# A change to a kernel

A Trainium2 kernel in Tile. Each change is traced through the code before it is run; then its result is given, and at the end why.

## The inputs

From the reference program:

~~~python
D_MODEL = 1024
BATCH = 1
SEQ = 1024
DEPTH = 1
D_MIX = D_MODEL
ML_HEADS = 4
ML_DH = 96
ML_W = ML_HEADS * ML_DH
ML_CHUNK = 64
ML_CONV = 4
SB_HEADS = 6
SB_DH = 64
SB_W = SB_HEADS * SB_DH
SB_BLOCK = 128
S5_GROUP_CH = 16
S5_W = D_MIX - ML_W - SB_W
S5_GROUPS = S5_W // S5_GROUP_CH
S5_STATE = 64
S5_DT_MIN = 1e-3
S5_DT_MAX = 1e-1
D_FF = 2816
FFN_CONV = 3
EPS = 1e-6
IN_WIDTHS = (2 * ML_W, ML_W, ML_W, 2 * ML_HEADS, SB_W, SB_W, SB_W, S5_W)
N_IN = 4 * ML_W + 2 * ML_HEADS + 3 * SB_W + S5_W
kernel_name = 'hymba_style_mlstm_stickbreak_s5_hybrid'
_first_inputs = setup_inputs
_narrow_inputs = setup_inputs
~~~

The reference program's inputs, by name, type and shape:

~~~text
x: float32 [1, 1024, 1024]
norm_mix_g: float32 [1, 1024]
w_in: float32 [1, 1024, 2952]
ml_conv_w: float32 [1, 4, 768]
ml_conv_b: float32 [1, 768]
ml_gate_b: float32 [1, 8]
ml_out_g: float32 [1, 4, 96]
sb_q_g: float32 [1, 64]
sb_k_g: float32 [1, 64]
sb_out_g: float32 [1, 6, 64]
s5_a_re: float32 [1, 16, 64]
s5_a_im: float32 [1, 16, 64]
s5_log_dt: float32 [1, 16]
s5_b_re: float32 [1, 16, 64, 16]
s5_b_im: float32 [1, 16, 64, 16]
s5_c_re: float32 [1, 16, 16, 64]
s5_c_im: float32 [1, 16, 16, 64]
s5_d: float32 [1, 16, 16]
s5_glu_w: float32 [1, 256, 256]
s5_glu_b: float32 [1, 256]
s5_out_g: float32 [1, 256]
w_out: float32 [1, 1024, 1024]
norm_ffn_g: float32 [1, 1024]
ffn_w_up: float32 [1, 1024, 5632]
ffn_conv_w: float32 [1, 3, 2816]
ffn_w_down: float32 [1, 2816, 1024]
~~~

## The kernel

This version passes the check below. Parts that the changes do not touch are left out, as marked.

~~~python
from contextlib import ExitStack
import numpy as np
import concourse.bacc as bacc
import concourse.bass as bass
import concourse.tile as tile
from concourse import mybir
from concourse.bass_utils import run_bass_kernel_spmd
F32 = mybir.dt.float32
F32R = mybir.dt.float32r
BF16 = mybir.dt.bfloat16
I32 = mybir.dt.int32
AF = mybir.ActivationFunctionType
ALU = mybir.AluOpType
AX = mybir.AxisListType
PSUM = bass.MemoryType.PSUM
DRAM = bass.MemoryType.DRAM
P = 128
T = 1024
NT = T // P
D = 1024
KD = D // P
EPS = 1e-6
NEG = -1e30
MLH, MLD = 4, 96
SBH, SBD = 6, 64
S5G, S5H, S5P = 16, 16, 64
CH = 8
NCH = T // CH
FF = 2816
NF = FF // P
FG = 2
O_QK, O_V, O_O, O_IF, O_SQ, O_SK, O_SV, O_U = 0, 768, 1152, 1536, 1544, 1928, 2312, 2696
# ... lines 33 to 40 left out
NPRM = _n
# ... lines 42 to 49 left out
NP5 = _n
CST = {}
# ... lines 52 to 58 left out
class Kernel:
# ... lines 60 to 63 left out
    def pool(self, name, bufs=1, side=None, space=None):
        st = ExitStack()
        self.open.append(st)
        kw = {} if space is None else {"space": space}
        p = st.enter_context(self.tc.tile_pool(name=name, bufs=bufs, side=side, **kw))
        return st, p
    def tt(self, out, a, b, op, eng=None):
        (eng or self.nc.vector).tensor_tensor(out=out, in0=a, in1=b, op=op)
    def mul(self, out, a, b, eng=None):
        self.tt(out, a, b, ALU.mult, eng)
    def add(self, out, a, b, eng=None):
        self.tt(out, a, b, ALU.add, eng)
    def sub(self, out, a, b, eng=None):
        self.tt(out, a, b, ALU.subtract, eng)
    def ts(self, out, a, s1, op0, s2=None, op1=None, eng=None):
        kw = {} if op1 is None else {"op1": op1}
        (eng or self.nc.vector).tensor_scalar(out=out, in0=a, scalar1=s1, scalar2=s2, op0=op0, **kw)
    def stt(self, out, a, s, b, op0, op1):
        self.nc.vector.scalar_tensor_tensor(out=out, in0=a, scalar=s, in1=b, op0=op0, op1=op1)
    def act(self, out, a, f, bias=None, scale=None):
        kw = {}
        if bias is not None:
            kw["bias"] = bias
        if scale is not None:
            kw["scale"] = scale
        self.nc.scalar.activation(out=out, in_=a, func=f, **kw)
    def rsqrt(self, y, ss, v, t, mean, eps):
        self.ts(v, ss, mean, ALU.mult, eps, ALU.add)
        self.act(t, v, AF.Ln)
        self.act(y, t, AF.Exp, scale=-0.5)
# ... lines 94 to 122 stand in the diff
                    ((src[k][0][:, tsl], src[k][1][:, tsl]), (group[kp][0][:, csl], group[kp][1][:, csl]))
                )
            self.mm3(ps[:, :N], pairs)
            evict(t, ps[:, :N])
    def feat_pairs(self, group, m, half, src, ks=range(KD)):
        pairs = []
        hs = slice(half * 512, half * 512 + 512)
        for k in ks:
            kp, k2 = divmod(k, 2)
            csl = slice(k2 * 256 + m * P, k2 * 256 + (m + 1) * P)
            pairs.append(
                ((group[kp][0][:, csl], group[kp][1][:, csl]), (src[k][0][:, hs], src[k][1][:, hs]))
            )
        return pairs
    def feat_major(self, group, src, evict):
        for m in range(2):
            for half in range(2):
                ps = self.pj.tile([P, 512], F32, tag="pj", name="pj")
                self.mm3(ps, self.feat_pairs(group, m, half, src))
                evict(m, half, ps)
    def rstd_rows(self, S, col, R, tmp_pool, mean, dtag="rs_d"):
        nc = self.nc
        ps = self.tr.tile([P, 512], F32, tag="tr", name="tr")
        for t in range(NT):
            nc.tensor.matmul(out=ps[:, t:t + 1], lhsT=S[:, t * P:(t + 1) * P], rhs=self.ones[:, 0:1], start=True, stop=True)
        v = tmp_pool.tile([P, NT], F32, tag="rs_v", name="rs_v")
        t_ = tmp_pool.tile([P, NT], F32, tag="rs_t", name="rs_t")
        self.rsqrt(col, ps[:, :NT], v, t_, mean, EPS)
        dg = tmp_pool.tile([P, NT, P], F32, tag=dtag, name="rs_d")
        for t in range(NT):
            self.ts(dg[:, t, :], self.ident, col[:, t:t + 1], ALU.mult)
        for half in range(2):
            ps = self.tr.tile([P, 512], F32, tag="tr", name="tr")
            nc.tensor.matmul(out=ps, lhsT=self.ones, rhs=dg[:, half * 4:half * 4 + 4, :], start=True, stop=True)
            nc.scalar.copy(out=R[:, half * 512:half * 512 + 512], in_=ps)
    def run(self, upto="all"):
        nc, a = self.nc, self.a
        L, Rt = "left", "right"
        st_c, cp = self.pool("const", side=L)
        st_w, self.wp = self.pool("wst", side=L)
        st_h, hp = self.pool("hT", side=L)
# ... lines 164 to 171 stand in the diff
        prm = cp.tile([P, NPRM], F32, name="prm")
        self.prm = lambda n: prm[:, PRM[n][0]:PRM[n][1]]
        C = lambda n: cst[:, CST[n][0]:CST[n][1]]
        self.ident, self.flip, self.last, self.triu = C("ident"), C("flip"), C("last"), C("triu")
        self.delta = C("delta")
        self.ones = cp.tile([P, P], F32, name="ones")
        nc.vector.memset(self.ones, 1.0)
        self.identb = cp.tile([P, P], BF16, name="identb")
        self.sbmask = cp.tile([P, P], BF16, name="sbmask")
        self.mlmask = cp.tile([P, P], BF16, name="mlmask")
        self.R = cp.tile([P, T], F32, name="R")
# ... lines 183 to 191 stand in the diff
        self.ts(self.qg8, self.prm("qg"), SBD ** -0.5, ALU.mult)
        for k in range(KD):
            xk = xp.tile([P, T], F32, tag="xk", name="xk", bufs=3)
            nc.sync.dma_start(out=xk, in_=a["xT"][k])
            if k % 2 == 0:
# ... lines 197 to 213 stand in the diff
                pool, tag = (self.pj, "pj") if m == 0 else (self.pz, "pz")
                ups[m, half] = pool.tile([P, 512], F32, tag=tag, name="ups")
        for k in range(KD):
            for m in range(2):
                for half in range(2):
# ... lines 219 to 257 stand in the diff
            for t in range(NT):
                self.tap(f"sbv{t}", sbv[t])
            self.tap("gz", self.gz.rearrange("p a b -> p (a b)"))
            return
        st_e.close()
        st_s, self.sp = self.pool("sb", side=Rt)
        for p in range(3):
            self.sb_pair(p, zp)
        self.sb_norm()
        st_s.close()
        if upto == "sb":
            for t in range(NT):
                self.tap(f"sbv{t}", sbv[t])
            return
        st_z.close()
        st_v, vp = self.pool("vo", side=Rt)
        st_m, mp = self.pool("ml", side=Rt)
        st_q, qp = self.pool("mlq", side=Rt)
        self.ml_qk(mp, qp)
        st_q.close()
        st_g, gp = self.pool("mlg", side=Rt)
# ... lines 279 to 297 left out
    def mixed(self, st_h, st_v, st_k, hm):
# ... lines 299 to 302 left out
        def parts(k, cols, src, gain):
            hi, lo = mix[k]
            self.act(hi[:, cols], src, AF.Copy, scale=gain)
            self.stt(lo[:, cols], src, gain, hi[:, cols].bitcast(F32), ALU.mult, ALU.subtract)
        for k in range(6):
            src = hm if k < 3 else self.sbv
            gain = self.prm("mlg" if k < 3 else "sbg")[:, k % 3:k % 3 + 1]
            for half in range(2):
                ps = self.tr.tile([P, 512], F32, tag="tr", name="tr")
# ... lines 312 to 318 left out
        st_x2, xp = self.pool("x2", side="right")
        self.x2 = [xp.tile([P, T], F32, name=f"x2_{k}") for k in range(KD)]
        self.g2 = [(xp.tile([P, T], F32R, name=f"gh{k}"), xp.tile([P, T], F32R, name=f"gl{k}")) for k in range(KD)]
        st_y, yp = self.pool("x2t", side="right")
        S = yp.tile([P, T], F32, name="S2")
        gf = self.prm("gffn")
        for p in range(4):
            g = self.wgroup(a["w_out"][p])
            def evict(m, half, ps):
                n = 2 * p + m
                hs = slice(half * 512, half * 512 + 512)
                res = self.wp.tile([P, 512], F32, tag="wr", name="wr", bufs=4)
# ... lines 331 to 333 left out
                hi, lo = self.g2[n]
# ... lines 335 to 338 left out
                else:
                    sq = yp.tile([P, 512], F32, tag="sq2", name="sq2", bufs=2)
# ... lines 341 to 346 left out
    def ffn(self):
# ... lines 348 to 353 left out
        R = self.R
# ... lines 355 to 358 left out
        def up(f):
# ... lines 360 to 375 left out
            hi = fp.tile([P, T], F32R, tag="ah", name="ah", bufs=2 * FG)
            lo = fp.tile([P, T], F32R, tag="al", name="al", bufs=2 * FG)
# ... lines 378 to 380 left out
        def wdown(f):
            hi = fp.tile([P, D], F32R, tag="dh", name="dh", bufs=FG + 1)
            lo = fp.tile([P, D], F32R, tag="dl", name="dl", bufs=FG + 1)
            for half in range(2):
                hs = slice(half * 512, half * 512 + 512)
                raw = self.wp.tile([P, 512], F32, tag="wr", name="wr", bufs=4)
# ... lines 387 to 390 left out
        def down(acts, ws, last):
            for n in range(KD):
                for half in range(2):
                    hs = slice(half * 512, half * 512 + 512)
                    ps = pd.tile([P, 512], F32, tag="pd", name="pd")
                    ns = slice(n * P, (n + 1) * P)
# ... lines 397 to 401 left out
        for f in range(NF):
            acts.append(up(f))
            ws.append(wdown(f))
# ... lines 405 to 407 left out
            if len(acts) == FG:
                pend, acts, ws = (acts, ws), [], []
        down(*pend, True)
    def ml_qk(self, mp, qp):
        nc = self.nc
        self.qk = [mp.tile([MLD, T], F32, name=f"qk{h}") for h in range(8)]
# ... lines 414 to 420 stand in the diff
                if half == 0:
                    raws[m2] = qp.tile([P, T + 3], F32, tag="raw", name="raw", bufs=2)
                    nc.vector.memset(raws[m2][:, 0:3], 0.0)
                raw = raws[m2]
                self.mul(raw[:, 3 + half * 512:3 + half * 512 + 512], ps, self.R[:, half * 512:half * 512 + 512])
                if half == 0:
                    return
                acc = qp.tile([P, T], F32, tag="cacc", name="cacc", bufs=2)
                self.ts(acc, raw[:, 0:T], cw[:, m, 0:1], ALU.mult, cb[:, m:m + 1], ALU.add)
                for i in range(1, 4):
                    self.stt(acc, raw[:, i:i + T], cw[:, m, i:i + 1], acc, ALU.mult, ALU.add)
                self.act(acc, acc, AF.Silu)
                f = m * P
                while f < (m + 1) * P:
                    h, d = divmod(f, MLD)
# ... lines 436 to 438 left out
            self.feat_major(g, self.hT, evict)
    def ml_gates(self, mp, gp):
        nc = self.nc
        sm = lambda n: mp.tile([P, NT, MLH], F32, name=n)
# ... lines 443 to 446 left out
        self.act(l, l, AF.Exp, scale=-1.0)
# ... lines 448 to 452 left out
        ps = self.tr.tile([P, 512], F32, tag="tr", name="tr")
# ... lines 454 to 456 left out
        for n, src in (("lfr", lf), ("itr", it)):
            rows[n] = gp.tile([MLH, T], F32, name=n)
            for half in range(2):
                ps = self.tr.tile([P, 512], F32, tag="tr", name="tr")
# ... lines 461 to 466 left out
        ps = self.tr.tile([P, 512], F32, tag="tr", name="tr")
# ... lines 468 to 471 left out
        ps = self.tr.tile([P, 512], F32, tag="tr", name="tr")
        nc.tensor.matmul(out=ps[:, 0:32], lhsT=self.last, rhs=flat(m), start=True, stop=True)
        nc.vector.tensor_copy(out=flat(ml), in_=ps[:, 0:32])
        ps = self.tr.tile([P, 512], F32, tag="tr", name="tr")
# ... lines 476 to 487 left out
        self.act(self.em, m, AF.Exp, scale=-1.0)
# ... lines 489 to 498 left out
            ps = self.tr.tile([P, 512], F32, tag="tr", name="tr")
# ... lines 500 to 507 left out
    def ml_vo(self, vp):
        nc = self.nc
        self.vt = [vp.tile([P, MLH, MLD + 1], F32, name=f"vt{c}") for c in range(NT)]
        self.sg = [vp.tile([P, MLH * MLD], F32, name=f"sg{c}") for c in range(NT)]
        ncol = vp.tile([P, NT], F32, name="ncol")
        self.ts(ncol, self.col, -1.0, ALU.mult)
        for c in range(NT):
            nc.vector.memset(self.vt[c][:, :, MLD:MLD + 1], 1.0)
        def put(p):
            def f(t, ps):
                o0, vcols = 0, (256, 128, 0)[p]
                lo = 256 * p
                if vcols:
                    hh, d = divmod(lo, MLD)
                    at = 0
                    while at < vcols:
                        hh, d = divmod(lo + at, MLD)
                        n = min(MLD - d, vcols - at)
                        self.act(self.vt[t][:, hh, d:d + n], ps[:, at:at + n], AF.Copy, scale=self.col[:, t:t + 1])
                        at += n
                if vcols < 256:
                    n = 256 - vcols
                    o0 = (0, 0, 128)[p]
                    sg = self.sg[t][:, o0:o0 + n]
                    self.act(sg, ps[:, vcols:256], AF.Exp, scale=ncol[:, t:t + 1])
                    self.ts(sg, sg, 1.0, ALU.add)
# ... lines 534 to 540 stand in the diff
        W = MLD + 1
        Cst = None
        ld = MLH * MLD
        for c in range(NT):
            tsl = slice(c * P, (c + 1) * P)
            q = [self.qk[h][:, tsl] for h in range(4)]
# ... lines 547 to 550 left out
            pe = self.pz.tile([P, MLH, P], F32, tag="pz", name="pz")
            nc.tensor.matmul(out=pe, lhsT=self.al[:, c, :], rhs=rb, start=True, stop=False)
            nc.tensor.matmul(out=pe, lhsT=self.identb, rhs=self.mlmask.unsqueeze(1).broadcast_to([P, MLH, P]), start=False, stop=True)
            E = mp.tile([P, MLH, P], F32, tag="E", name="E", bufs=2)
            self.act(E, pe, AF.Exp)
            pss = self.pz.tile([P, MLH, P], F32, tag="pz", name="pz")
            for h in range(4):
                nc.tensor.matmul(out=pss[:, h, :], lhsT=k[h], rhs=q[h], start=True, stop=True)
            self.mul(E, pss, E)
            pn = self.pv.tile([P, 512], F32, tag="pv", name="pv")
            pnv = pn[:, 0:MLH * W].rearrange("p (h w) -> p h w", h=MLH)
            for h in range(4):
                nc.tensor.matmul(out=pnv[:, h, :], lhsT=E[:, h, :], rhs=self.vt[c][:, h, :], start=True, stop=True)
# ... lines 564 to 570 stand in the diff
                self.mul(nd, piv, isc.broadcast_to([P, MLH, W]))
                self.add(nd, pnv, nd)
            else:
                nc.vector.tensor_copy(out=nd, in_=pnv)
            sm = lambda n: mp.tile([P, MLH], F32, tag=n, name=n, bufs=2)
            dn, s2, fv, ft, fr = sm("dn"), sm("s2"), sm("mfv"), sm("mft"), sm("mfr")
            den = nd[:, :, MLD]
            self.stt(dn, den, -1.0, den, ALU.mult, ALU.max)
            self.tt(dn, dn, self.em[:, c, :], ALU.max)
            nc.vector.reciprocal(out=dn, in_=dn)
            h_ = mp.tile([P, MLH, MLD], F32, tag="h", name="h", bufs=2)
            self.mul(h_, nd[:, :, 0:MLD], dn.unsqueeze(2).broadcast_to([P, MLH, MLD]))
            sq = mp.tile([P, MLH, MLD], F32, tag="msq", name="msq", bufs=2)
            self.mul(sq, h_, h_, nc.gpsimd)
            nc.vector.tensor_reduce(out=s2, in_=sq, axis=AX.X, op=ALU.add)
            self.rsqrt(fr, s2, fv, ft, 1.0 / MLD, EPS)
            self.mul(h_, h_, fr.unsqueeze(2).broadcast_to([P, MLH, MLD]), nc.gpsimd)
            self.mul(self.sg[c], h_.rearrange("p h d -> p (h d)"), self.sg[c], nc.gpsimd)
            if c == NT - 1:
                break
            pk = self.tr.tile([P, 512], F32, tag="tr", name="tr")
            for h in range(4):
                nc.tensor.transpose(out=pk[:, h * MLD:(h + 1) * MLD], in_=k[h], identity=self.ident[0:MLD, 0:MLD])
            kw = mp.tile([P, MLH, MLD], F32, tag="kw", name="kw", bufs=2)
            self.mul(kw, pk[:, 0:ld].rearrange("p (h d) -> p h d", h=MLH), self.ws[:, c, :].unsqueeze(2).broadcast_to([P, MLH, MLD]))
            pc = self.tr.tile([P, 512], F32, tag="tr", name="tr")
# ... lines 597 to 599 left out
            new = mp.tile([MLD, MLH, W], F32, tag="C", name="C", bufs=2)
            if Cst is None:
                nc.vector.tensor_copy(out=new, in_=pcv)
            else:
                for h in range(4):
                    self.stt(new[:, h, :], Cst[:, h, :], self.dec[0:MLD, c, h:h + 1], pcv[:, h, :], ALU.mult, ALU.add)
# ... lines 606 to 612 stand in the diff
            self.act(zq[t], ps, AF.Copy, scale=self.col[:, t:t + 1])
            sq = zp.tile([P, 256], F32, tag="zsq", name="zsq", bufs=2)
            self.mul(sq, zq[t], zq[t], nc.gpsimd)
            nc.vector.tensor_reduce(out=ss[:, t, :], in_=sq.rearrange("p (h d) -> p h d", h=4), axis=AX.X, op=ALU.add)
        self.tok_major(g, 256, self.hT, evict)
        fac = zp.tile([P, NT, 4], F32, tag="fac", name="fac")
        v_ = zp.tile([P, NT, 4], F32, tag="fv", name="fv")
        t_ = zp.tile([P, NT, 4], F32, tag="ft", name="ft")
        self.rsqrt(fac, ss, v_, t_, 1.0 / SBD, EPS)
        for h in range(2):
            zn = []
            for t in range(NT):
                z2 = sp.tile([P, 2, 2, SBD], F32, tag=f"zn{t}", name=f"zn{t}")
                for c in range(2):
                    cs = slice((2 * c + h) * SBD, (2 * c + h + 1) * SBD)
                    self.mul(z2[:, c], zq[t][:, cs].unsqueeze(1).broadcast_to([P, 2, SBD]),
                             fac[:, t, 2 * c + h:2 * c + h + 1].unsqueeze(2).broadcast_to([P, 2, SBD]), nc.gpsimd)
                zn.append(z2)
            QH = sp.tile([P, T], F32R, tag="QH", name="QH", bufs=2)
            QL = sp.tile([P, T], F32R, tag="QL", name="QL", bufs=2)
            KS = sp.tile([P, T], F32R, tag="KS", name="KS", bufs=2)
            for half in range(2):
                hs = slice(half * 512, half * 512 + 512)
                ps = self.tr.tile([P, 512], F32, tag="tr", name="tr")
# ... lines 637 to 641 left out
                ps = self.tr.tile([P, 512], F32, tag="tr", name="tr")
# ... lines 643 to 645 left out
                kg = self.prm("kg")
                self.act(KS[:, hs], ps, AF.Copy, scale=kg)
                lo = slice(64, 128)
# ... lines 649 to 655 left out
            out = self.pv.tile([P, 512], F32, tag="pv", name="pv")
# ... lines 657 to 660 left out
                z = self.pz.tile([P, 512], F32, tag="pz", name="pz")
# ... lines 662 to 680 left out
                ps = self.tr.tile([P, 512], F32, tag="tr", name="tr")
# ... lines 682 to 689 left out
    def sb_norm(self):
        nc, sp = self.nc, self.sp
        ss = sp.tile([P, NT, SBH], F32, name="hss")
        for t in range(NT):
            sq = sp.tile([P, SBH * SBD], F32, tag="hsq", name="hsq", bufs=2)
# ... lines 695 to 701 left out
    def exp_acc(self, ep, x, n, tag, want):
# ... lines 703 to 715 left out
        self.stt(e, p, 1.0, f, ALU.add, ALU.mult)
        self.ts(s, nf, 8388608.0, ALU.mult, 1065353216.0, ALU.add)
# ... lines 718 to 725 left out
        self.stt(em1, two, 1.0, e, ALU.subtract, ALU.add)
        return out, em1
    def cmul(self, outr, outi, ar, ai, br, bi, t1, t2, eng=None):
        self.mul(t1, ar, br, eng)
        self.mul(t2, ai, bi, eng)
        self.sub(outr, t1, t2, eng)
# ... lines 732 to 751 stand in the diff
        x = sm("xr")
        self.mul(x, ar, dt)
        r, em1 = self.exp_acc(ep, x, NP, "er", True)
        th = sm("th")
        self.mul(th, Q("aim"), dt)
        kf = sm("kf")
        self.ts(kf, th, 0.15915494309189535, ALU.mult, 12582912.0, ALU.add)
        self.ts(kf, kf, 12582912.0, ALU.subtract)
        c1 = 6.28125
        c2 = float(np.float32(1.93500518798828125e-3))
        c3 = float(2 * np.pi - c1 - c2)
        for c in (c1, c2, c3):
            self.stt(th, kf, -c, th, ALU.mult, ALU.add)
        self.ts(th, th, -3.1415925, ALU.max, 3.1415925, ALU.min)
        sn, s2, cm1, cs = sm("sn"), sm("s2"), sm("cm1"), sm("cs")
        self.act(sn, th, AF.Sin)
        self.act(s2, th, AF.Sin, scale=0.5)
# ... lines 769 to 775 stand in the diff
        self.mul(Pi[:, :, 1], r, sn)
        for k in range(2, 9):
            self.cmul(Pr[:, :, k], Pi[:, :, k], Pr[:, :, k - 1], Pi[:, :, k - 1], Pr[:, :, 1], Pi[:, :, 1], t1, t2)
        lr, fr, fi, dn = sm("lr"), sm("fr"), sm("fi"), sm("dn")
        self.mul(lr, em1, cs)
        self.add(lr, lr, cm1)
        self.mul(t1, ar, ar)
        self.mul(t2, Q("aim"), Q("aim"))
        self.add(dn, t1, t2)
        nc.vector.reciprocal(out=dn, in_=dn)
        li = Pi[:, :, 1]
        self.mul(t1, lr, ar)
        self.mul(t2, li, Q("aim"))
        self.add(fr, t1, t2)
        self.mul(fr, fr, dn)
        self.mul(t1, li, ar)
        self.mul(t2, lr, Q("aim"))
        self.sub(fi, t1, t2)
        self.mul(fi, fi, dn)
        br, bi = ep.tile([P, NP, 16], F32, name="br"), ep.tile([P, NP, 16], F32, name="bi")
        u1, u2 = ep.tile([P, NP, 16], F32, name="u1"), ep.tile([P, NP, 16], F32, name="u2")
        bc = lambda s: s.unsqueeze(2).broadcast_to([P, NP, 16])
        self.cmul(br, bi, Q3("bre"), Q3("bim"), bc(fr), bc(fi), u1, u2)
        wr, wi, r8 = sm("wr8"), sm("wi8"), sm("r8")
        nc.vector.tensor_copy(out=wr, in_=cs)
        nc.vector.tensor_copy(out=wi, in_=sn)
        nc.vector.tensor_copy(out=r8, in_=r)
        def square(zr, zi):
            self.mul(t1, zr, zr)
            self.mul(t2, zi, zi)
            self.stt(zi, zr, 2.0, zi, ALU.mult, ALU.mult)
            self.sub(zr, t1, t2)
# ... lines 808 to 817 stand in the diff
        while n < NCH:
            b3 = lambda s: s.unsqueeze(2).broadcast_to([P, NP, n])
            self.cmul(Wr[:, :, n:2 * n], Wi[:, :, n:2 * n], Wr[:, :, 0:n], Wi[:, :, 0:n], b3(wr), b3(wi),
                      ta[:, :, 0:n], tb[:, :, 0:n])
            n *= 2
# ... lines 823 to 830 stand in the diff
            nc.vector.tensor_copy(out=Prr[:, :, j], in_=Pr[:, :, 7 - j])
            nc.vector.tensor_copy(out=Pir[:, :, j], in_=Pi[:, :, 7 - j])
# ... lines 833 to 844 stand in the diff
                for q in range(4):
                    nc.tensor.transpose(out=ps[:, q * P:(q + 1) * P], in_=src[:, q4 * 4 + q, :, :], identity=self.ident)
                nc.scalar.copy(out=dst[:, q4 * 4:q4 * 4 + 4, :], in_=ps.rearrange("p (q x) -> p q x", q=4))
        Bd = ep.tile([P, NP, 2, 32], F32, name="Bd")
        nc.vector.memset(Bd, 0.0)
        for g2 in range(2):
# ... lines 851 to 876 stand in the diff
                                         lhsT=M_[:, q4 * 4 + q, g2 * 64:g2 * 64 + 64],
                                         rhs=U[:, (q4 * 4 + q) * 2 + g2, :], start=True, stop=True)
            qs = slice(q4 * 4, q4 * 4 + 4)
            v = lambda c: ps[c].rearrange("p (q x) -> p q x", q=4)
            va = ep.tile([P, 4, NCH], F32, tag="va", name="va")
            vb = ep.tile([P, 4, NCH], F32, tag="vb", name="vb")
            self.mul(va, v(0), Wr[:, qs])
            self.mul(vb, v(1), Wi[:, qs])
            self.add(Vr[:, qs], va, vb)
            va = ep.tile([P, 4, NCH], F32, tag="va", name="va")
            vb = ep.tile([P, 4, NCH], F32, tag="vb", name="vb")
# ... lines 888 to 913 stand in the diff
                    g = pr * 2 + g2
                    o = ps[:, q * P:(q + 1) * P]
# ... lines 916 to 947 stand in the diff
TABLE_SET = {AF.Exp: 6, AF.Ln: 6, AF.Sin: 9, AF.Gelu_apprx_tanh: 11, AF.Sigmoid: 2, AF.Silu: 18}
def place_tables(nc):
    n, have = 0, None
    for block in nc.main_func.blocks:
        todo = block.instructions
        at = 0
# ... lines 954 to 962 left out
def _pack(w, cols):
    w = w[:, cols]
    n = w.shape[1]
    return np.ascontiguousarray(w.reshape(4, 2, P, n).transpose(0, 2, 1, 3).reshape(4, P, 2 * n))
def _r(lo, n):
    return list(range(lo, lo + n))
def _constants():
    c = np.zeros((P, NCST), np.float32)
    i = np.arange(P)
    put = lambda n, v: c.__setitem__((slice(0, v.shape[0]), slice(CST[n][0], CST[n][0] + v.shape[1])), v)
    put("ident", np.eye(P, dtype=np.float32))
    put("flip", np.eye(P, dtype=np.float32)[::-1])
    put("sbmask", np.where(i[:, None] + i[None, :] <= P - 1, np.float32(NEG), np.float32(0)))
    put("mlmask", np.where(i[:, None] > i[None, :], np.float32(NEG), np.float32(0)))
    last = np.zeros((P, P), np.float32)
    last[P - 1] = 1
    put("last", last)
    put("triu", (i[:, None] <= i[None, :]).astype(np.float32))
    dl = np.zeros((36, 4, P), np.float32)
# ... lines 982 to 984 left out
    put("delta", dl.reshape(36, 512))
    return c
def host(inputs):
    x = {k: np.asarray(v) for k, v in inputs.items()}
    f = np.float32
    o = {}
# ... lines 991 to 998 stand in the diff
    o["w_out"] = np.stack([_pack(x["w_out"][0], _r(256 * p, 256)) for p in range(4)])
    o["w_up"] = np.stack([_pack(x["ffn_w_up"][0], _r(P * p, P) + _r(FF + P * p, P)) for p in range(NF)])
    o["w_dn"] = np.ascontiguousarray(x["ffn_w_down"][0].reshape(NF, P, 2, 512).transpose(0, 2, 1, 3))
    prm = np.zeros((P, NPRM), f)
    def put(n, v):
        v = np.asarray(v, f).reshape(v.shape[0], -1)
        prm[:v.shape[0], PRM[n][0]:PRM[n][1]] = v
    cols = lambda v, n: v.reshape(n, P).T
    put("gmix", cols(x["norm_mix_g"][0], KD))
    put("gffn", cols(x["norm_ffn_g"][0], KD))
    put("mlg", cols(x["ml_out_g"][0].reshape(-1), 3))
    put("sbg", cols(x["sb_out_g"][0].reshape(-1), 3))
    put("s5g", cols(x["s5_out_g"][0], 2))
    put("glub", cols(x["s5_glu_b"][0], 2))
    put("convw", x["ml_conv_w"][0].T.reshape(6, P, 4).transpose(1, 0, 2))
    put("convb", cols(x["ml_conv_b"][0], 6))
    put("gateb", np.broadcast_to(x["ml_gate_b"][0], (P, 8)))
    put("qg", np.concatenate([x["sb_q_g"][0]] * 2)[:, None])
    put("kg", np.concatenate([x["sb_k_g"][0]] * 2)[:, None])
    put("fconv", x["ffn_conv_w"][0].T.reshape(NF, P, 3).transpose(1, 0, 2))
    o["prm"] = prm
    p5 = np.zeros((P, NP5), f)
# ... lines 1021 to 1030 left out
    dd = np.zeros((2, 16, 8, 16), f)
    for g in range(S5G):
        for h in range(16):
            dd[g % 2, h, g // 2, h] = x["s5_d"][0][g, h]
    put5("dd", dd.reshape(32, 128))
    put5("gluw", x["s5_glu_w"][0].reshape(2, P, 256).transpose(1, 0, 2))
    o["p5"] = p5
    o["cst"] = _constants()
    return o
def build(tc, aps, tap=None, upto="all"):
    with ExitStack() as ctx:
        k = Kernel(ctx, tc, aps, tap)
        k.run(upto)
        for st in reversed(k.open):
            st.close()
def kernel(**inputs):
    arrays = host(inputs)
# ... lines 1048 to 1054 stand in the diff
    return np.ascontiguousarray(r.results[0]["out"].reshape(D, T).T).reshape(1, T, D)
~~~

## The check

Each version is built for the chip and then run in the instruction-level simulator with its race detector on. The run must end, and the outputs must be finite and agree with the reference within bounds. A version can fail by a data race, a semaphore race, a deadlock, NaN or inf, wrong values, a read of memory that it has not written, or a refusal by the build. The simulator fills memory that was never written with NaN and refuses most reads of bytes that still belong to an earlier tile. Tile gives a tile its slot at its first write; tiles of one tag take their slots in the order in which the code first writes them, while other ready work may be reordered; a deadlock over slots is found when the kernel is built.

## Change 1, to the kernel above

~~~diff
--- before.py
+++ after.py
@@ -94,29 +94,32 @@
         self.stt(t, y, -0.5, y, ALU.mult, ALU.mult)
         self.mul(t, t, v)
         self.stt(y, t, 1.5, y, ALU.add, ALU.mult)
-    def wunit(self, src, n):
+    def wunit(self, src, n, eng=None):
+        with self.tc.high_priority():
+            return self.wunit_(src, n, eng)
+    def wunit_(self, src, n, eng):
         nc = self.nc
         raw = self.wp.tile([P, 512], F32, tag="wr", name="wr", bufs=4)
         nc.sync.dma_start(out=raw[:, :n], in_=src)
         hi = self.wp.tile([P, 512], F32R, tag="wh", name="wh", bufs=6)
         lo = self.wp.tile([P, 512], F32R, tag="wl", name="wl", bufs=6)
         self.nc.vector.tensor_copy(out=hi[:, :n], in_=raw[:, :n])
-        self.sub(lo[:, :n], raw[:, :n], hi[:, :n].bitcast(F32))
+        self.sub(lo[:, :n], raw[:, :n], hi[:, :n].bitcast(F32), eng)
         return hi, lo
-    def wgroup(self, src, n=512):
-        return [self.wunit(src[kp], n) for kp in range(4)]
+    def wgroup(self, src, eng=None):
+        return [self.wunit(src[kp], 512, eng) for kp in range(4)]
     def mm3(self, ps, pairs):
         n, last = 0, 3 * len(pairs) - 1
         for (lh, ll), (rh, rl) in pairs:
             for l, r in ((lh, rh), (lh, rl), (ll, rh)):
                 self.nc.tensor.matmul(out=ps, lhsT=l, rhs=r, start=n == 0, stop=n == last)
                 n += 1
-    def tok_major(self, group, N, src, evict):
+    def tok_major(self, group, N, src, evict, per=2):
         for t in range(NT):
             ps = self.pj.tile([P, 512], F32, tag="pj", name="pj")
             pairs = []
             for k in range(KD):
-                kp, k2 = divmod(k, 2)
+                kp, k2 = divmod(k, per)
                 tsl = slice(t * P, (t + 1) * P)
                 csl = slice(k2 * N, (k2 + 1) * N)
                 pairs.append(
@@ -164,8 +167,8 @@
         st_d, self.dram = self.pool("dram", space=DRAM)
         st_tr, self.tr = self.pool("tr", bufs=2, space=PSUM)
         st_pj, self.pj = self.pool("pj", bufs=2, space=PSUM)
-        st_pz, self.pz = self.pool("pz", bufs=2, space=PSUM)
-        st_pv, self.pv = self.pool("pv", bufs=2, space=PSUM)
+        st_pz, self.pz = self.pool("pz", bufs=3, space=PSUM)
+        st_pv, self.pv = self.pool("pv", bufs=1, space=PSUM)
         self.st_pj, self.st_pz, self.st_pv = st_pj, st_pz, st_pv
         st_k, keep = self.pool("keep", side=Rt)
         cst = cp.tile([P, NCST], F32, name="cst")
@@ -183,9 +186,16 @@
         self.col = cp.tile([P, NT], F32, name="col")
         hT = [(hp.tile([P, T], F32R, name=f"hh{k}"), hp.tile([P, T], F32R, name=f"hl{k}")) for k in range(KD)]
         self.hT = hT
+        self.h5 = [keep.tile([P, T], F32, name=f"h5{m}") for m in range(2)]
+        self.sbv = sbv = [keep.tile([P, SBH * SBD], F32, name=f"sbv{j}") for j in range(NT)]
+        self.gz = keep.tile([P, NT, 8], F32, name="gz")
+        st_e, ep = self.pool("s5", side=Rt)
+        p5 = ep.tile([P, NP5], F32, name="p5")
         st_x, xp = self.pool("xst", side=L)
-        nc.sync.dma_start(out=prm, in_=a["prm"])
-        S = xp.tile([P, T], F32, name="xS")
+        nc.scalar.dma_start(out=prm, in_=a["prm"])
+        nc.scalar.dma_start(out=p5, in_=a["p5"])
+        nc.scalar.dma_start(out=cst, in_=a["cst"])
+        S = [xp.tile([P, T], F32, name=f"xS{i}") for i in range(2)]
         ugroup = []
         gm = self.prm("gmix")
         self.qg8 = cp.tile([P, 1], F32, name="qg8")
@@ -197,17 +207,17 @@
                 ugroup.append(self.wunit(a["w_u"][k // 2], 512))
             self.act(hT[k][0], xk, AF.Copy, scale=gm[:, k:k + 1])
             self.stt(hT[k][1], xk, gm[:, k:k + 1], hT[k][0].bitcast(F32), ALU.mult, ALU.subtract)
-            sq = xp.tile([P, T], F32, tag="sq", name="sq", bufs=2)
-            self.act(sq, xk, AF.Square)
-            if k == 0:
-                nc.gpsimd.tensor_copy(out=S, in_=sq)
+            if k < 2:
+                self.act(S[k], xk, AF.Square)
             else:
-                self.add(S, S, sq, nc.gpsimd)
-            if k == 1:
-                nc.sync.dma_start(out=cst, in_=a["cst"])
+                sq = xp.tile([P, T], F32, tag="sq", name="sq", bufs=2)
+                self.act(sq, xk, AF.Square)
+                self.add(S[k % 2], S[k % 2], sq, (nc.gpsimd, nc.vector)[k % 2])
+        self.add(S[0], S[0], S[1])
         nc.vector.tensor_copy(out=self.identb, in_=self.ident)
         nc.vector.tensor_copy(out=self.sbmask, in_=C("sbmask"))
         nc.vector.tensor_copy(out=self.mlmask, in_=C("mlmask"))
+        s5 = self.s5_prep(ep, p5)
         ups = {}
         for m in range(2):
             for half in range(2):
@@ -219,39 +229,40 @@
                     (lh, ll), (rh, rl) = self.feat_pairs(ugroup, m, half, hT, [k])[0]
                     for n, (l, r) in enumerate(((lh, rh), (lh, rl), (ll, rh))):
                         nc.tensor.matmul(out=ups[m, half], lhsT=l, rhs=r, start=k == 0 and n == 0, stop=k == KD - 1 and n == 2)
-        self.rstd_rows(S, self.col, self.R, xp, 1.0 / D)
+        self.rstd_rows(S[0], self.col, self.R, xp, 1.0 / D, "xS1")
         self.tap("R", self.R)
         self.ud = self.dram.tile([2, P, T], F32, name="ud")
         for m in range(2):
-            um = xp.tile([P, CH, NCH], F32, tag="um", name="um", bufs=2)
+            um = xp.tile([P, CH, NCH], F32, tag="xk", name="um", bufs=3)
             for half in range(2):
                 cs = slice(half * 64, half * 64 + 64)
                 v = lambda ap: ap.rearrange("p (c j) -> p j c", j=CH)
                 self.mul(um[:, :, cs], v(ups[m, half]), v(self.R[:, half * 512:half * 512 + 512]))
             nc.sync.dma_start(out=self.ud[m], in_=um)
         st_x.close()
+        s5 = self.s5_mats(ep, *s5)
+        self.s5_main(ep, *s5)
+        st_y, yp = self.pool("vg", side=L)
+        NV = SBH * SBD
+        def put_v(t, ps):
+            tmp = yp.tile([P, NV], F32, tag="vtmp", name="vtmp", bufs=2)
+            self.act(tmp, ps[:, :NV], AF.Copy, scale=self.col[:, t:t + 1])
+            self.stt(self.gz[:, t, :], ps[:, NV:NV + 8], self.col[:, t:t + 1], self.prm("gateb"), ALU.mult, ALU.add)
+            fl = self.pz.tile([P, 512], F32, tag="pz", name="fl")
+            nc.tensor.matmul(out=fl[:, :NV], lhsT=self.flip, rhs=tmp, start=True, stop=True)
+            nc.vector.tensor_copy(out=sbv[t], in_=fl[:, :NV])
+        g = []
+        for k in range(KD):
+            with self.tc.high_priority():
+                raw = self.wp.tile([P, 512], F32, tag="wr", name="wr", bufs=4)
+                nc.sync.dma_start(out=raw[:, :NV + 8], in_=a["w_vg"][k])
+                hi, lo = yp.tile([P, NV + 8], F32R, name=f"vh{k}"), yp.tile([P, NV + 8], F32R, name=f"vl{k}")
+                nc.vector.tensor_copy(out=hi, in_=raw[:, :NV + 8])
+                self.sub(lo, raw[:, :NV + 8], hi.bitcast(F32))
+                g.append((hi, lo))
+        self.tok_major(g, NV + 8, hT, put_v, 1)
+        st_y.close()
         st_z, zp = self.pool("zqk", side=L)
-        sbv = [keep.tile([P, SBH * SBD], F32, name=f"sbv{j}") for j in range(NT)]
-        self.sbv = sbv
-        self.h5 = [keep.tile([P, T], F32, name=f"h5{m}") for m in range(2)]
-        self.gz = keep.tile([P, NT, 8], F32, name="gz")
-        st_e, ep = self.pool("s5", side=Rt)
-        self.s5(ep)
-        def put_v(cols):
-            def f(t, ps):
-                n = cols.stop - cols.start
-                tmp = zp.tile([P, 256], F32, tag="vtmp", name="vtmp", bufs=2)
-                self.act(tmp[:, :n], ps[:, :n], AF.Copy, scale=self.col[:, t:t + 1])
-                if ps.shape[-1] > n:
-                    self.stt(self.gz[:, t, :], ps[:, n:n + 8], self.col[:, t:t + 1], self.prm("gateb"), ALU.mult, ALU.add)
-                fl = self.tr.tile([P, 512], F32, tag="tr", name="tr")
-                nc.tensor.matmul(out=fl[:, :n], lhsT=self.flip, rhs=tmp[:, :n], start=True, stop=True)
-                nc.vector.tensor_copy(out=sbv[t][:, cols], in_=fl[:, :n])
-            return f
-        g = self.wgroup(a["w_v2"], 272)
-        self.tok_major(g, 136, hT, put_v(slice(256, 384)))
-        g = self.wgroup(a["w_v01"])
-        self.tok_major(g, 256, hT, put_v(slice(0, 256)))
         if upto == "s5":
             for m in range(2):
                 self.tap(f"h5{m}", self.h5[m])
@@ -414,7 +425,7 @@
         cw = self.prm("convw").rearrange("p (m i) -> p m i", m=6)
         cb = self.prm("convb")
         for p in range(3):
-            g = self.wgroup(self.a["w_qk"][p])
+            g = self.wgroup(self.a["w_qk"][p], self.nc.gpsimd)
             raws = {}
             def evict(m2, half, ps):
                 m = 2 * p + m2
@@ -534,7 +545,7 @@
                     nc.vector.reciprocal(out=sg, in_=sg)
             return f
         for p in range(3):
-            g = self.wgroup(self.a["w_vo"][p])
+            g = self.wgroup(self.a["w_vo"][p], self.nc.gpsimd)
             self.tok_major(g, 256, self.hT, put(p))
     def ml_chunks(self, mp):
         nc = self.nc
@@ -564,7 +575,7 @@
             isc = self.isc[:, c, :].unsqueeze(2)
             nd = mp.tile([P, MLH, W], F32, tag="nd", name="nd", bufs=2)
             if c > 0:
-                pi = self.pv.tile([P, 512], F32, tag="pv", name="pv")
+                pi = self.pz.tile([P, 512], F32, tag="pz", name="pz")
                 piv = pi[:, 0:MLH * W].rearrange("p (h w) -> p h w", h=MLH)
                 for h in range(4):
                     nc.tensor.matmul(out=piv[:, h, :], lhsT=q[h], rhs=Cst[:, h, :], start=True, stop=True)
@@ -606,7 +617,7 @@
             Cst = new
     def sb_pair(self, p, zp):
         nc, sp = self.nc, self.sp
-        g = self.wgroup(self.a["w_sqk"][p])
+        g = self.wgroup(self.a["w_sqk"][p], self.nc.gpsimd)
         zq = [zp.tile([P, 256], F32, tag=f"zq{t}", name=f"zq{t}") for t in range(NT)]
         ss = zp.tile([P, NT, 4], F32, tag="ss", name="ss")
         def evict(t, ps):
@@ -732,20 +743,15 @@
         self.mul(t1, ar, bi, eng)
         self.mul(t2, ai, br, eng)
         self.add(outi, t1, t2, eng)
-    def s5(self, ep):
+    def s5_prep(self, ep, p5):
         nc, a = self.nc, self.a
         NP = 8
         gp = nc.gpsimd
-        p5 = ep.tile([P, NP5], F32, name="p5")
-        nc.sync.dma_start(out=p5, in_=a["p5"])
         Q = lambda n: p5[:, P5[n][0]:P5[n][1]]
         Q3 = lambda n: Q(n).rearrange("p (q h) -> p q h", q=NP)
         sm = lambda n: ep.tile([P, NP], F32, name=n)
+        self.gluw = Q("gluw").rearrange("p (k n) -> p k n", k=2)
         big = lambda tag, n, shape=None: ep.tile(shape or [P, T], F32, tag=tag, name=n)
-        U = ep.tile([P, S5G, NCH], F32, name="U")
-        for j in range(CH):
-            src = self.ud.rearrange("m (g h) (j c) -> j h (m g) c", g=8, j=CH)[j]
-            nc.sync.dma_start(out=U[j * 16:(j + 1) * 16, :, :], in_=src)
         ar = sm("ar")
         self.ts(ar, Q("are"), -1e-4, ALU.min)
         dt, _ = self.exp_acc(ep, Q("ldt"), NP, "ed", False)
@@ -769,7 +775,7 @@
         self.stt(cm1, s2, -2.0, s2, ALU.mult, ALU.mult)
         self.ts(cs, cm1, 1.0, ALU.add)
         Pr, Pi = ep.tile([P, NP, 9], F32, name="Pr"), ep.tile([P, NP, 9], F32, name="Pi")
-        t1, t2 = sm("t1"), sm("t2")
+        t1, t2 = sm("q1"), sm("q2")
         nc.vector.memset(Pr[:, :, 0], 1.0)
         nc.vector.memset(Pi[:, :, 0], 0.0)
         self.mul(Pr[:, :, 1], r, cs)
@@ -808,10 +814,10 @@
         for _ in range(3):
             square(wr, wi)
             self.mul(r8, r8, r8)
-        Wr = big("s8", "Wr", [P, NP, NCH])
-        Wi = big("s9", "Wi", [P, NP, NCH])
-        ta = big("s0", "wta", [P, NP, NCH])
-        tb = big("s1", "wtb", [P, NP, NCH])
+        Wr = big("A", "Wr", [P, NP, NCH])
+        Wi = big("B", "Wi", [P, NP, NCH])
+        ta = big("t0", "wta", [P, NP, NCH])
+        tb = big("t1", "wtb", [P, NP, NCH])
         nc.vector.memset(Wr[:, :, 0:1], 1.0)
         nc.vector.memset(Wi[:, :, 0:1], 0.0)
         n = 1
@@ -823,8 +829,9 @@
             if n < NCH:
                 square(wr, wi)
         shp = [P, NP, CH, 16]
-        Zr, Zi = big("s0", "Zr", shp), big("s1", "Zi", shp)
-        za, zb = big("s2", "za", shp), big("s3", "zb", shp)
+        Z2 = big("u", "Z2", [P, 2, NP, CH, 16])
+        Zr, Zi = Z2[:, 0], Z2[:, 1]
+        za, zb = big("t0", "za", shp), big("t1", "zb", shp)
         bb = lambda b_: b_.unsqueeze(2).broadcast_to(shp)
         Prr, Pir = ep.tile([P, NP, CH], F32, name="Prr"), ep.tile([P, NP, CH], F32, name="Pir")
         for j in range(CH):
@@ -833,12 +840,19 @@
         pb = lambda p_: p_.unsqueeze(3).broadcast_to(shp)
         self.cmul(Zr, Zi, pb(Prr), pb(Pir), bb(br), bb(bi), za, zb)
         hshp = [P, NP, 9, 16]
-        Hr, Hi = big("s4", "Hr", hshp), big("s5", "Hi", hshp)
-        ha, hb = big("xr", "ha", hshp), big("xi", "hb", hshp)
+        Hr, Hi = big("E", "Hr", hshp), big("F", "Hi", hshp)
+        h2 = big("kg", "h2", [P, 2, NP, 9, 16])
+        ha, hb = h2[:, 0], h2[:, 1]
         hpw = lambda p_: p_.unsqueeze(3).broadcast_to(hshp)
         hcc = lambda c_: c_.unsqueeze(2).broadcast_to(hshp)
         self.cmul(Hr, Hi, hpw(Pr), hpw(Pi), hcc(Q3("cre")), hcc(Q3("cim")), ha, hb, gp)
-        Mr, Mi = big("s2", "Mr", [P, NP, P]), big("s3", "Mi", [P, NP, P])
+        return Wr, Wi, r8, Zr, Zi, Hr, Hi, br, bi, Q3("dd")
+    def s5_mats(self, ep, Wr, Wi, r8, Zr, Zi, Hr, Hi, br, bi, dd):
+        nc = self.nc
+        NP = 8
+        gp = nc.gpsimd
+        big = lambda tag, n, shape=None: ep.tile(shape or [P, T], F32, tag=tag, name=n)
+        Mr, Mi = big("C", "Mr", [P, NP, P]), big("D", "Mi", [P, NP, P])
         for src, dst in ((Zr, Mr), (Zi, Mi)):
             for q4 in range(2):
                 ps = self.tr.tile([P, 512], F32, tag="tr", name="tr")
@@ -851,26 +865,36 @@
             ps_, gs_ = slice(g2 * 64, g2 * 64 + 64), slice(g2 * 16, g2 * 16 + 16)
             nc.vector.tensor_copy(out=Bd[ps_, :, 0, gs_], in_=br[ps_])
             self.ts(Bd[ps_, :, 1, gs_], bi[ps_], -1.0, ALU.mult)
-        Kp = ep.tile([32, NP, P], F32, name="Kp")
+        Kp = big("t0", "Kp", [32, NP, P])
         for q4 in range(2):
-            ps = self.pv.tile([P, 512], F32, tag="pv", name="pv")
+            ps = self.tr.tile([P, 512], F32, tag="tr", name="tr")
             for q in range(4):
                 for c, H_ in ((0, Hr), (1, Hi)):
                     nc.tensor.matmul(out=ps[0:32, q * P:(q + 1) * P], lhsT=Bd[:, q4 * 4 + q, c, :],
                                      rhs=H_[:, q4 * 4 + q, 0:CH, :], start=c == 0, stop=c == 1)
             nc.scalar.copy(out=Kp[:, q4 * 4:q4 * 4 + 4, :], in_=ps[0:32, :].rearrange("p (q x) -> p q x", q=4))
-        self.add(Kp[:, :, 0:16], Kp[:, :, 0:16], Q3("dd")[0:32])
+        self.add(Kp[:, :, 0:16], Kp[:, :, 0:16], dd[0:32])
         Kg = ep.tile([P, S5G, P], F32, tag="kg", name="Kg")
         gp.memset(Kg, 0.0)
         kv = Kg.rearrange("p (q two) x -> p q two x", two=2)
         for j in range(CH):
             for g2 in range(2):
                 nc.sync.dma_start(out=kv[j * 16:(j + 1) * 16, :, g2, j * 16:P], in_=Kp[g2 * 16:(g2 + 1) * 16, :, 0:P - j * 16])
-        Vr, Vi = big("s0", "Vr", [P, NP, NCH]), big("s1", "Vi", [P, NP, NCH])
+        return Wr, Wi, r8, Mr, Mi, Hr, Hi, Kg
+    def s5_main(self, ep, Wr, Wi, r8, Mr, Mi, Hr, Hi, Kg):
+        nc, a = self.nc, self.a
+        NP = 8
+        gp = nc.gpsimd
+        big = lambda tag, n, shape=None: ep.tile(shape or [P, T], F32, tag=tag, name=n)
+        U = big("u", "U", [P, S5G, NCH])
+        for j in range(CH):
+            src = self.ud.rearrange("m (g h) (j c) -> j h (m g) c", g=8, j=CH)[j]
+            nc.sync.dma_start(out=U[j * 16:(j + 1) * 16, :, :], in_=src)
+        Vr, Vi = big("t0", "Vr", [P, NP, NCH]), big("t1", "Vi", [P, NP, NCH])
         for q4 in range(2):
             ps = {}
             for c, M_ in ((0, Mr), (1, Mi)):
-                ps[c] = self.pv.tile([P, 512], F32, tag="pv", name="pv")
+                ps[c] = self.tr.tile([P, 512], F32, tag="tr", name="tr")
                 for q in range(4):
                     for g2 in range(2):
                         nc.tensor.matmul(out=ps[c][g2 * 64:g2 * 64 + 64, q * P:(q + 1) * P],
@@ -888,26 +912,30 @@
             self.mul(va, v(1), Wr[:, qs])
             self.mul(vb, v(0), Wi[:, qs])
             self.sub(Vi[:, qs], va, vb)
-        Yr, Yi = big("s2", "Yr", [P, NP, NCH]), big("s3", "Yi", [P, NP, NCH])
+        Yr, Yi = big("C", "Yr", [P, NP, NCH]), big("D", "Yi", [P, NP, NCH])
         for q in range(NP):
             for v_, y_ in ((Vr, Yr), (Vi, Yi)):
                 nc.vector.tensor_tensor_scan(out=y_[:, q, :], data0=r8[:, q:q + 1].broadcast_to([P, NCH]), data1=v_[:, q, :],
                                              initial=0.0, op0=ALU.mult, op1=ALU.add)
-        Xr, Xi = big("xr", "Xr", [P, NP, NCH + 1]), big("xi", "Xi", [P, NP, NCH + 1])
+        Xr, Xi = big("t0", "Xr", [P, NP, NCH + 1]), big("t1", "Xi", [P, NP, NCH + 1])
         nc.vector.memset(Xr[:, :, 0:1], 0.0)
         nc.vector.memset(Xi[:, :, 0:1], 0.0)
-        xa, xb = big("s0", "xa", [P, NP, NCH]), big("s1", "xb", [P, NP, NCH])
-        self.mul(xa, Yr, Wr)
-        self.mul(xb, Yi, Wi, gp)
-        self.sub(Xr[:, :, 1:], xa, xb)
-        xa, xb = big("s0", "xa", [P, NP, NCH]), big("s1", "xb", [P, NP, NCH])
-        self.mul(xa, Yr, Wi)
-        self.mul(xb, Yi, Wr, gp)
-        self.stt(Xi[:, :, 1:].rearrange("p q c -> p q c"), xa, -1.0, xb, ALU.mult, ALU.subtract)
+        for q4 in range(2):
+            qs = slice(q4 * 4, q4 * 4 + 4)
+            xa = ep.tile([P, 4, NCH], F32, tag="va", name="xa")
+            xb = ep.tile([P, 4, NCH], F32, tag="vb", name="xb")
+            self.mul(xa, Yr[:, qs], Wr[:, qs])
+            self.mul(xb, Yi[:, qs], Wi[:, qs], gp)
+            self.sub(Xr[:, qs, 1:], xa, xb)
+            xa = ep.tile([P, 4, NCH], F32, tag="va", name="xa")
+            xb = ep.tile([P, 4, NCH], F32, tag="vb", name="xb")
+            self.mul(xa, Yr[:, qs], Wi[:, qs])
+            self.mul(xb, Yi[:, qs], Wr[:, qs], gp)
+            self.stt(Xi[:, qs, 1:], xa, -1.0, xb, ALU.mult, ALU.subtract)
         yd = self.dram.tile([2, P, T], F32, name="yd")
         for m in range(2):
             for g2 in range(2):
-                ps = self.pv.tile([P, 512], F32, tag="pv", name="pv")
+                ps = self.tr.tile([P, 512], F32, tag="tr", name="tr")
                 rows = slice(g2 * 64, g2 * 64 + 64)
                 for q in range(4):
                     pr = m * 4 + q
@@ -916,32 +944,31 @@
                     nc.tensor.matmul(out=o, lhsT=Kg[:, g, :], rhs=U[:, g, :], start=True, stop=False)
                     nc.tensor.matmul(out=o, lhsT=Hr[rows, pr, 1:9, :], rhs=Xr[rows, pr, 0:NCH], start=False, stop=False)
                     nc.tensor.matmul(out=o, lhsT=Hi[rows, pr, 1:9, :], rhs=Xi[rows, pr, 0:NCH], start=False, stop=True)
-                yg = big(f"s{8 + g2}", "yg", [P, 4, NCH])
+                yg = big("AB"[g2], "yg", [P, 4, NCH])
                 self.act(yg, ps.rearrange("p (q x) -> p q x", q=4), AF.Gelu_apprx_tanh)
                 dst = yd[m].rearrange("(q two h) (j c) -> j two h q c", two=2, h=16, j=CH)
                 for j in range(CH):
                     nc.sync.dma_start(out=dst[j, g2], in_=yg[j * 16:(j + 1) * 16])
-        yT = [big(f"s{m}", "yT") for m in range(2)]
+        yT = [big("CD"[m], "yT") for m in range(2)]
         for m in range(2):
             nc.sync.dma_start(out=yT[m], in_=yd[m])
-        gw = Q("gluw").rearrange("p (k n) -> p k n", k=2)
-        sg = [big(f"s{2 + m}", "sg") for m in range(2)]
+        gw = self.gluw
+        sg = [big(f"t{m}", "sg") for m in range(2)]
         for m in range(2):
             for half in range(2):
                 hs = slice(half * 512, half * 512 + 512)
-                ps = self.pv.tile([P, 512], F32, tag="pv", name="pv")
+                ps = self.tr.tile([P, 512], F32, tag="tr", name="tr")
                 for k in range(2):
                     nc.tensor.matmul(out=ps, lhsT=gw[:, k, m * P:(m + 1) * P], rhs=yT[k][:, hs], start=k == 0, stop=k == 1)
                 self.act(sg[m][:, hs], ps, AF.Sigmoid, bias=self.prm("glub")[:, m:m + 1])
-        sq = [big(f"s{4 + m}", "sq5") for m in range(2)]
+        sq = [big("EF"[m], "sq5") for m in range(2)]
         for m in range(2):
             self.mul(sg[m], sg[m], yT[m], gp)
             self.mul(sq[m], sg[m], sg[m], gp)
-        Sq = big("s8", "Sq5")
-        self.add(Sq, sq[0], sq[1], gp)
-        R5 = big("s9", "R5")
-        col5 = sm("col5")
-        self.rstd_rows(Sq, col5, R5, ep, 1.0 / 256, "s0")
+        self.add(sq[0], sq[0], sq[1], gp)
+        R5 = big("u", "R5")
+        col5 = ep.tile([P, NT], F32, name="col5")
+        self.rstd_rows(sq[0], col5, R5, ep, 1.0 / 256, "kg")
         for m in range(2):
             v = lambda ap: ap.rearrange("p (j c) -> p c j", j=CH)
             self.stt(self.h5[m].rearrange("p (c j) -> p c j", j=CH), v(sg[m]), self.prm("s5g")[:, m:m + 1], v(R5), ALU.mult, ALU.mult)
@@ -991,8 +1018,7 @@
     o["xT"] = np.ascontiguousarray(x["x"][0].T).reshape(KD, P, T)
     w = x["w_in"][0]
     o["w_u"] = _pack(w, _r(O_U, 256))
-    o["w_v2"] = _pack(w, _r(O_SV + 256, 128) + _r(O_IF, 8))
-    o["w_v01"] = _pack(w, _r(O_SV, 256))
+    o["w_vg"] = np.ascontiguousarray(w[:, _r(O_SV, SBH * SBD) + _r(O_IF, 8)].reshape(KD, P, SBH * SBD + 8))
     o["w_sqk"] = np.stack([_pack(w, _r(O_SQ + 128 * p, 128) + _r(O_SK + 128 * p, 128)) for p in range(3)])
     o["w_qk"] = np.stack([_pack(w, _r(O_QK + 256 * p, 256)) for p in range(3)])
     o["w_vo"] = np.stack([_pack(w, _r(O_V + 256 * p, 256)) for p in range(3)])
@@ -1048,7 +1074,7 @@
     nc = bacc.Bacc("TRN2", target_bir_lowering=False, num_devices=1, dynamic_dma_scratch_size=1024)
     aps = {n: nc.dram_tensor(n, v.shape, F32, kind="ExternalInput").ap() for n, v in arrays.items()}
     aps["out"] = nc.dram_tensor("out", (KD, P, T), F32, kind="ExternalOutput").ap()
-    with tile.TileContext(nc) as tc:
+    with tile.TileContext(nc, schedule_with_timeline_sim=True) as tc:
         build(tc, aps)
     place_tables(nc)
     r = run_bass_kernel_spmd(nc, [arrays], core_ids=[0])
~~~

### Trace

1. Hunks in order.
- `wunit`/`wunit_`: same tags wr(4), wh(6), wl(6), now under `high_priority`; `lo` may be made on GpSimd. `wgroup` loses `n`, gains `eng`. `tok_major` gains `per`.
- PSUM: pz 2 to 3, pv 2 to 1.
- `h5`, `sbv`, `gz`, pool s5 and `p5` move before xst; prm, p5, cst load on the scalar queue.
- `S` becomes two tiles xS0, xS1.
- `s5_prep` runs before the u matmuls; `rstd_rows` uses tag xS1; `um` uses tag xk.
- New pool vg with vh/vl/vtmp; `w_vg` replaces `w_v2` and `w_v01`.
- `wgroup` callers pass GpSimd; `pi` moves to pz.
- s5 is split three ways with tags A to F, t0, t1, u, kg, va, vb; its PSUM work moves from pv to tr.
- `schedule_with_timeline_sim=True`.

2. PSUM sum: tr 2, pj 2, pz 3, pv 1 = 8 banks of 2 KiB, the whole memory. `ups` takes pj twice and pz twice, within 2 and 3. What ffn closes before it opens `pd` is left out, so its bank total cannot be formed.

3. SBUF peak: const, wst, hT and xst left, keep and s5 right. Widths from the puts: cst 1280 words = 5120 B, prm 132 words = 528, ones 512, three bf16 masks 768, R 4096, small tiles about 64: 11088. wst 16 × 2048 = 32768. hT 65536. xst: xS 8192, xk 12288, sq 8192, rs_v and rs_t 64: 28736. keep: 8192 + 12288 + 256 = 20736. Subtotal 158864.
s5: A to D 16384; t0, t1 at 8×129×4 = 4128 each, 8256; u 8192; E, F 4608 each, 9216; kg 9216; va, vb 4096; p5 1176 words = 4704; Pr, Pi 576; br, bi, u1, u2 2048; Prr, Pir 512; Bd 2048; small tiles about 1280. Sum 66528.
Total about 225392. The 224 KiB partition is 229376; less the 1024-byte scratch that `dynamic_dma_scratch_size=1024` asks for, if that counts per partition, 228352 remains. About 2.9 KB is free. The exp_acc tiles are partly unseen, but at 32 B each they do not use that up. Tight, and it fits on this count.
vg needs 2×1536 + 16×1568 = 28160, below the 28736 xst gave back.

4. Does any shared tag lose live data, or wait on itself?
- u: Z2 (last read by the transposes into Mr, Mi), then U, then R5. U's last reader is the `Kg`/`U` matmul, ahead of `rstd_rows(..., R5, ...)`.
- t0: wta, za, Kp, Vr, Xr, sg0. Kp's last readers are the Kg DMAs, written before Vr; Vr's readers are the scans, before the Xr memset; Xr's matmuls all precede sg0.
- t1: wtb, zb, Vi, Xi, sg1, same shape.
- C, D: Mr/Mi, Yr/Yi, yT. Yr is last read in the xa/xb loop, before yT.
- E, F: Hr/Hi, then sq, after the last y matmul.
- A, B: Wr/Wi, then yg; the second yg waits for the first one's DMAs.
- kg: h2 (9216 B), Kg (8192), rs_d (4096), each dead before the next.
Every chain follows code order with no later tile feeding an earlier one.

5. Name collisions in the one-buffer pool ep: `sm("t1")` and `sm("t2")` would now meet the big tag t1, with t1 live across `square` while wtb is used. The line `t1, t2 = sm("q1"), sm("q2")` separates them. `sm("xr")` and `sm("s2")` no longer share with any large tile.

6. xS1: the diagonal tile is NT×P×4 = 4096 B, the same as S[1]. `self.add(S[0], S[0], S[1])` is S[1]'s last read and comes before it. Sums: k=0 and 1 write S directly, k=2 adds to S[0] on GpSimd, k=3 to S[1] on VectorE, k=7 to S[1]. Eight squares in all. `um` is 8×128 floats, equal to xk.

7. tr with two slots: in the V loop ps[0] and ps[1] are both held until the four products are formed. Does something need tr between? The products read PSUM into va/vb and Vr/Vi only. q4=1 then takes the slots. `mul(va, v(0), Wr)` has one PSUM input on VectorE, legal.

8. pv with one slot: in `ml_chunks`, `pn` is read by `add(nd, pnv, nd)`, while `pi` now sits on pz. Holding both on pv would have jammed; `self.pz.tile` closes that. pz sees pe, pss, pi in turn with three slots. In `sb_head` `out` is a single name; its evacuation is left out, and nothing printed keeps two alive.

9. vg values: `w_vg` is [8,128,392]; with per=1, `divmod(k, 1)` = (k, 0), columns 0:392. For k=0, 3 and 7 the group index is 0, 3 and 7, matching src[k]. 392 fp32 fit one bank. `put_v` takes 0:384 as V and 384:392 as gates, the order `_r(O_SV, 384) + _r(O_IF, 8)` packs. `sbv[t]` is written whole; ScalarE and VectorE reads of the same bank are ordered by Tile.

10. Can hoisted weight loads deadlock? The vg raws fill four wr slots and wait for vh/vl space under xst, whose release needs the um DMA, hence `ups` and R. None of these needs a new wr slot: ugroup's raws come first in code order. Raw 4 waits for raw 0's release, which itself follows xst's release, so no raw stands in front of um on the sync queue.
In `mixed`, the `res` tiles of group p take wr before the raws of p+1; those raws may wait on wh, freed by group p's matmuls. No cycle appears.

11. Moved reads: prm is written by the scalar-queue DMA before `qg8` and the gains; p5 before `s5_prep`; cst before identb; ud before U through a tracked DRAM tile. `self.gluw` and `dd` are views of p5, and ep closes only at `st_e.close()`. HWDGE loads from ACT are legal.

12. GpSimd `lo`: SBUF inputs and output, no PSUM; elementwise there is slower but legal. Xi's halves write columns 1: for qs 0:4 and 4:8, and column 0 is memset, so the 0:NCH reads are covered. The sign -xa - xb is unchanged.

13. Pool closing: on the left, xst closes before vg opens and vg before zqk; on the right, s5 sits above keep and closes before sb. Each side stays stacked, although s5 now closes under a later left pool.

14. Nothing found fails. The riskiest points are the SBUF total, closed by the sum in step 3 subject to unseen small tiles, and the t1 slot, closed by the q1/q2 rename. Forecast: the version should pass, with residual risk in the space limit and in slot order under the hoisting.

Verdict before the run: it passes the check (chance of passing: 77 in 100).

### Result

The version passed the check.

## Why change 1 passed

A near version deadlocked:

~~~text
DeadlockException: Deadlock detected!
Tile wr_1007 (needed by I-1008, InstDMACopy from kernel.py::255) is waiting for a slot of tag 'wr' (without tag= or offset=, a tile's tag is its name) of pool 'wst' (bufs=4); all of that tag's slots are held by wr_1001, wr_983, wr_989, wr_995.
Tile wtb_394 (needed by I-398, InstTensorTensor from kernel.py::71) is waiting for a slot of tag 't1' of pool 's5' (bufs=1); all of that tag's slots are held by t1_294.
Tile za_464 (needed by I-484, InstTensorTensor from kernel.py::71) is waiting for a slot of tag 't0' of pool 's5' (bufs=1); all of that tag's slots are held by wta_393.
[cut]
~~~

From that version to this one (the hunks that bear on the fault; 9 others are left out):

~~~diff
--- before.py
+++ after.py
@@ -775,5 +776,5 @@
         self.ts(cs, cm1, 1.0, ALU.add)
         Pr, Pi = ep.tile([P, NP, 9], F32, name="Pr"), ep.tile([P, NP, 9], F32, name="Pi")
-        t1, t2 = sm("t1"), sm("t2")
+        t1, t2 = sm("q1"), sm("q2")
         nc.vector.memset(Pr[:, :, 0], 1.0)
         nc.vector.memset(Pi[:, :, 0], 0.0)
~~~

The easiest place to break is tag `t1` in pool `s5`, opened with the default `bufs=1`. A tile without `tag=` or `offset=` takes its name as tag, as the message says. `tb = big("t1", "wtb", [P, NP, NCH])` takes its slot in the doubling loop's `cmul`, while the small scratch is still needed by later `square(wr, wi)` calls. `t1, t2 = sm("q1"), sm("q2")` keeps the scratch on other tags.

The near version has `t1, t2 = sm("t1"), sm("t2")`. Its message says exactly this: `wtb_394` waits for tag `t1`, held by `t1_294`. The first `cmul` of the loop needs `wtb`; the scratch is released only after a `square` that follows that `cmul` in the loop and overwrites the `wr` and `wi` which that `cmul` reads, so neither can move. `za_464` waits for `wta_393`, which the same stuck loop still needs. The `wr_1007` line is likely downstream: hoisted V/gate loads hold all four slots, their `vh`/`vl` tiles waiting for room that `xst` still holds. The kernel before the change also had `sm("t1")`, but no large tile there had tag `t1`, so nothing met it. The other hunks were not run separately, and the message is cut.

On a chip. No chip run of this version is shown, and a pass in the simulator leaves that open.

The trace in hindsight. The forecast was right. Step 5 decided it, with the rename and the live range across `square`.

Step 1 is too wide in "`wgroup` callers pass GpSimd": the three changed callers do, but `g = self.wgroup(a["w_out"][p])` in `mixed` passes no engine and stays on VectorE.

Step 5 is false in "`sm("t1")` and `sm("t2")` would now meet the big tag t1": only `sm("t1")` does; no large tile has tag `t2`.

Step 10 is false in "no raw stands in front of um on the sync queue": the first four V/gate raws need only `wr` slots, which the `ugroup` raws free, so up to four can go ahead; only from the fifth on must they wait. They do not block `um`, so its conclusion stands.

The totals 158864, 66528 and 225392 recount. The pass settles the space doubt of step 3, which guessed the small tiles and the scratch, and the slot-order doubt of step 10. Steps 2, 3, 8 and 10 leaned on left-out lines.

To carry over. When large buffers are regrouped under new short tags in a one-buffer Tile pool, check every untagged tile's name against those tags, and whether the small tile is still needed after the large one's first write.
